# A change to a kernel

A Trainium2 kernel in Tile. Each change is traced through the code before it is run; then its result is given, and at the end why.

## The inputs

From the reference program:

~~~python
D_MODEL = 1024
BATCH = 1
SEQ = 512
DEPTH = 1
N_MEM = 256
N_BRANCH = 4
W_BRANCH = D_MODEL // 2
POOL_WINDOWS = (2, 4, 8, 16)
POOL_GROUP = W_BRANCH // len(POOL_WINDOWS)
DIL_GROUPS = ((128, 1), (512, 4), (2048, 16))
ATT_HEADS = 8
ATT_HEAD_DIM = W_BRANCH // ATT_HEADS
SSM_GROUP = 16
SSM_GROUPS = W_BRANCH // SSM_GROUP
SSM_STATE = 64
SGU_CHUNK = 128
SGU_GROUPS = 4
SGU_GROUP_DIM = W_BRANCH // SGU_GROUPS
X_HEADS = 4
X_HEAD_DIM = 128
D_FF = 4 * D_MODEL
REL_BUCKETS = 32
REL_MAX_DIST = 2048
EPS = 1e-6
NEG_INF = -1e30
N_ATT_COLS = 3 * len(DIL_GROUPS) * W_BRANCH
OFF_POOL = 0
OFF_ATT = OFF_POOL + W_BRANCH
OFF_SSM = OFF_ATT + N_ATT_COLS
OFF_SGU = OFF_SSM + W_BRANCH
OFF_GATE = OFF_SGU + 2 * W_BRANCH
IN_WIDTH = OFF_GATE + N_BRANCH * D_MODEL
kernel_name = 'hybrid_gated_parallel_mixer_block'
~~~

The reference program's inputs, by name, type and shape:

~~~text
x: float32 [1, 512, 1024]
mem: float32 [1, 256, 1024]
rel_bias: float32 [32, 24]
g_mix_pre: float32 [1, 1024]
g_mix_post: float32 [1, 1024]
w_in: float32 [1, 1024, 10752]
gate_b: float32 [1, 4, 1024]
pool_w: float32 [1, 4, 128, 128]
pool_scale: float32 [1, 512]
a_re: float32 [1, 32, 64]
a_im: float32 [1, 32, 64]
log_dt: float32 [1, 32]
b_re: float32 [1, 32, 64, 16]
b_im: float32 [1, 32, 64, 16]
c_re: float32 [1, 32, 16, 64]
c_im: float32 [1, 32, 16, 64]
d_skip: float32 [1, 512]
w_glu: float32 [1, 512, 512]
b_glu: float32 [1, 512]
sgu_ln_g: float32 [1, 512]
sgu_ln_b: float32 [1, 512]
w_s: float32 [1, 4, 128, 128]
b_s: float32 [1, 4, 128]
w_up: float32 [1, 4, 512, 1024]
w_out: float32 [1, 1024, 1024]
g_x_pre: float32 [1, 1024]
g_x_post: float32 [1, 1024]
g_mem: float32 [1, 1024]
w_cq: float32 [1, 1024, 512]
w_ckv: float32 [1, 1024, 1024]
w_co: float32 [1, 512, 1024]
g_ff_pre: float32 [1, 1024]
g_ff_post: float32 [1, 1024]
w_ff1: float32 [1, 1024, 4096]
w_ff2: float32 [1, 4096, 1024]
~~~

## The kernel

This version passes the check below. Parts that the changes do not touch are left out, as marked.

~~~python
from contextlib import ExitStack
import numpy as np
import concourse.bass as bass
import concourse.tile as tile
from concourse import mybir
from concourse._compat import with_exitstack
F32 = mybir.dt.float32
F32R = mybir.dt.float32r
AF = mybir.ActivationFunctionType
ALU = mybir.AluOpType
P = 128
T = 512
D = 1024
EPS = 1e-6
NEG = -1e30
HEADS = 8
NPAIR = 4
NST = 16
NPRE = 5
DILS = (1, 4, 16)
BANDS = (128, 128, 32)
OFF_POOL = 0
OFF_Q = 512
OFF_K = OFF_Q + 1536
OFF_V = OFF_K + 1536
OFF_SSM = 5120
OFF_SGU = OFF_SSM + 512
OFF_GATE = OFF_SGU + 1024
V_GMIX, V_GMEM, V_GATEB, V_POOLS, V_DSK, V_BGLU, V_ARE, V_AIM, V_LDT = 0, 8, 16, 48, 52, 56, 60, 76, 92
NV = 108
R_MIXPOST, R_XPRE, R_XPOST, R_FFPRE, R_FFPOST, R_LN, R_BS = range(7)
C_ID, C_TRI, C_CNT, C_SEL = 0, 128, 256, 320
NC_ = 320 + 256
INV2PI = float(np.float32(1.0 / (2.0 * np.pi)))
MAGIC = float(np.float32(1.5 * 2.0 ** 23))
# ... lines 36 to 38 left out
PI_LIM = float(np.float32(3.1415925))
HALF_PI = float(np.float32(np.pi / 2))
def chunk_order():
    o = [("L", "w_in", OFF_SSM), ("L", "w_in", OFF_SSM + 128), ("L", "w_in", OFF_POOL + 384), ("L", "w_in", OFF_POOL + 256)]
    o += [("L", "w_in", OFF_POOL + 128), ("L", "w_in", OFF_POOL)]
    o += [("R", "w_in", k, OFF_SGU + 512) for k in range(4)]
    o += [("L", "w_in", OFF_SGU + 128 * c) for c in range(4)]
    def gates(b):
        r = []
        for cp in range(4):
            r += [("L", "w_in", OFF_GATE + b * D + 128 * c) for c in (2 * cp, 2 * cp + 1)]
            r += [("U", "w_up", b, cp)]
        return r
    o += gates(0)
    o += [("L", "w_in", OFF_SSM + 256), ("L", "w_in", OFF_SSM + 384)]
    o += gates(3)
    for g in range(3):
        o += [("R", "w_in", k, OFF_V + 512 * g) for k in range(4)]
    for hp in range(NPAIR):
        for g in range(3):
            o += [("L", "w_in", OFF_Q + 512 * g + 128 * hp), ("L", "w_in", OFF_K + 512 * g + 128 * hp)]
    o += [("U", "w_glu", 0, cp) for cp in range(2)]
    o += gates(2)
    o += gates(1)
    early = [("P", "w_ff1", 128 * c) for c in range(NPRE)]
    for h in range(2):
        for k in range(4):
            o += [("R", "w_out", k, 512 * h)]
            if (h, k) in ((0, 1), (0, 2), (0, 3)):
                o += [early.pop(0)]
    o += [("L", "w_ckv", 128 * c) for c in range(4)]
    for k in range(4):
        o += [("R", "w_ckv", k, 512)]
        if k in (1, 3):
            o += [early.pop(0)]
    o += [("L", "w_cq", 128 * c) for c in range(4)]
    o += [("R", "w_co", k, 512 * h) for k in range(2) for h in range(2)]
# ... lines 76 to 78 left out
def host_chunk(w, d):
    if d[0] in "LP":
        return w[:, d[2]:d[2] + 128].reshape(8, 128, 128).transpose(1, 0, 2)
    if d[0] == "U":
        return w[d[2]][:, d[3] * 256:d[3] * 256 + 256].reshape(4, 128, 2, 128).transpose(1, 2, 0, 3)
    return w[d[2] * 256:d[2] * 256 + 256, d[3]:d[3] + 512].reshape(2, 128, 512).transpose(1, 0, 2)
@with_exitstack
def body(ctx: ExitStack, tc: tile.TileContext, xT, xn, memT, wch, vec, rows, cst, biasT, poolw, wsT, bst, cbd, out):
# ... lines 87 to 89 left out
    NGEN = 53
    WB = 6
    RB = 3
    LA = 3
    PER = 7
    NWARM = 12
    con = ctx.enter_context(tc.tile_pool(name="con", bufs=1))
    wraw = ctx.enter_context(tc.tile_pool(name="wraw", bufs=RB))
    whl = ctx.enter_context(tc.tile_pool(name="whl", bufs=WB))
    hp_ = ctx.enter_context(tc.tile_pool(name="hp", bufs=1))
    gen = ctx.enter_context(tc.tile_pool(name="gen", bufs=NGEN))
    sm = ctx.enter_context(tc.tile_pool(name="sm", bufs=24))
    ps = ctx.enter_context(tc.tile_pool(name="ps", bufs=8, space=bass.MemoryType.PSUM))
    act, dve, pool, pe, sp = nc.scalar, nc.vector, nc.gpsimd, nc.tensor, nc.sync
    def G(name, dt=F32, shape=None):
        return gen.tile(shape or [P, 512], dt, name=name, tag="g")
    def S(name, n=16, dt=F32):
        return sm.tile([P, n], dt, name=name, tag="s")
    def bank(name):
        return ps.tile([P, 512], F32, name=name, tag="b")
    def f32(a):
        return a.bitcast(F32)
    def acopy(o, i, scale=1.0):
        act.activation(out=o, in_=i, func=AF.Copy, scale=scale)
    def lo_of(lo, hi, src, scale=1.0):
        if isinstance(scale, float) and scale == 1.0:
            dve.tensor_sub(out=lo, in0=src, in1=f32(hi))
        else:
            dve.scalar_tensor_tensor(out=lo, in0=src, scalar=scale, in1=f32(hi), op0=ALU.mult, op1=ALU.subtract)
    fore, back = [], []
    def tick():
        pump()
        for q in (fore, back):
            for g in list(q):
                if next(g, "end") == "end":
                    q.remove(g)
    def later(g):
        fore.append(g)
    def now(g):
        if next(g, "end") != "end":
            fore.append(g)
    def finish(g):
        while g in fore or g in back:
            tick()
    def drain():
        while fore:
            tick()
    def split(hi, lo, src, scale=1.0):
        acopy(hi, src, scale)
        yield
        lo_of(lo, hi, src, scale)
        yield
    raws, queue, pre, at = [], [], [], [0, 0, 0, 0]
    def fetch():
        raw = wraw.tile([P, 1024], F32, name="wr", tag="wr")
        sp.dma_start(out=raw, in_=wch[at[0]])
        raws.append(raw)
        at[0] += 1
    def issue(parts=1):
        raw = raws.pop(0)
        if order[at[1]][0] == "P":
            pre.append([])
            for i in range(2):
                c = slice(512 * i, 512 * i + 512)
                hi, lo = G("ph", F32R), G("pl", F32R)
                acopy(hi, raw[:, c])
                dve.tensor_sub(out=lo, in0=raw[:, c], in1=f32(hi))
                pre[-1].append((hi, lo))
            at[1] += 1
            return
        hi = whl.tile([P, 1024], F32R, name="wh", tag="wh")
        lo = whl.tile([P, 1024], F32R, name="wl", tag="wl")
        for i in range(parts):
            c = slice(1024 * i // parts, 1024 * (i + 1) // parts)
            acopy(hi[:, c], raw[:, c])
            dve.tensor_sub(out=lo[:, c], in0=raw[:, c], in1=f32(hi[:, c]))
        queue.append((hi, lo))
        at[1] += 1
    def pump():
        if at[1] < len(order) and (order[at[1]][0] == "P" or len(queue) < min(LA, WB - at[3])):
            while len(raws) < 1:
                fetch()
            issue()
        while at[0] < min(len(order), at[1] + RB - 1):
            fetch()
    def chunk(*d, keep=0):
        while order[at[2]][0] == "P":
            at[2] += 1
        assert order[at[2]] == d, (order[at[2]], d)
        at[2] += 1
        at[3] = keep
        while not queue:
            pump()
        at[3] = keep + 1
        hi, lo = queue.pop(0)
        v, n = {"L": ("p (k c) -> p k c", {"k": 8}), "U": ("p (c k m) -> p c k m", {"c": 2, "k": 4}),
                "R": ("p (k c) -> p k c", {"k": 2})}[d[0]]
        return hi.rearrange(v, **n), lo.rearrange(v, **n)
    def mm3(o, lh, ll, rh, rl, start, stop):
        pe.matmul(out=o, lhsT=lh, rhs=rh, start=start, stop=False)
        pe.matmul(out=o, lhsT=lh, rhs=rl, start=False, stop=False)
        pe.matmul(out=o, lhsT=ll, rhs=rh, start=False, stop=stop)
    def proj(d, ah, al, n=T):
        wh, wl = chunk(*d)
        b = bank("pj")
        for k in range(8):
            mm3(b[:, :n], wh[:, k], wl[:, k], ah(k), al(k), k == 0, k == 7)
            if k == 3 and n == T:
                tick()
        tick()
        return b
    ct = con.tile([P, NC_], F32, name="ct")
    vt = con.tile([P, NV], F32, name="vt")
    ident = ct[:, C_ID:C_ID + 128]
    ones = con.tile([P, P], F32, name="ones")
    mhalf = con.tile([P, 16], F32, name="mhalf")
    mone = con.tile([P, 16], F32, name="mone")
    econ = con.tile([P, 16], F32, name="econ")
    selr = con.tile([8, 256], F32R, name="selr")
    gbh = con.tile([P, 32], F32, name="gbh")
    bgh = con.tile([P, 4], F32, name="bgh")
    hh = hp_.tile([P, 8, T], F32R, name="hh", tag="hh")
    hl = hp_.tile([P, 8, T], F32R, name="hl", tag="hl")
    def kth(t):
        return lambda k: t[:, k]
    def gx(k):
        return vt[:, V_GMIX + k:V_GMIX + k + 1]
    xk = [G("xk") for k in range(8)]
    xh = [G("xh", F32R) for k in range(8)]
    xl = [G("xl", F32R) for k in range(8)]
    sp.dma_start(out=vt, in_=vec)
    sp.dma_start(out=xk[0], in_=xT[:, 0])
    fetch()
    for k in range(1, 8):
        sp.dma_start(out=xk[k], in_=xT[:, k])
    for _ in range(2):
        fetch()
    sp.dma_start(out=ct, in_=cst)
    fetch()
    dve.memset(ones, 1.0)
    dve.memset(mhalf, -0.5)
    dve.memset(mone, -1.0)
    dve.memset(econ, float(np.float32(np.e)))
    wu = bank("wu")
    for _ in range(NWARM):
        pe.matmul(out=wu[:, 0:P], lhsT=ones, rhs=ones, start=True, stop=True)
    def xsplit(k):
        acopy(xh[k], xk[k], gx(k))
        lo_of(xl[k], xh[k], xk[k], gx(k))
    xsplit(0)
    issue(2)
    for k in range(1, 8):
        xsplit(k)
    issue()
    def rstd(o, ss, n, scale):
        v = S("var")
        dve.tensor_scalar(out=v[:, :n], in0=ss, scalar1=scale, scalar2=EPS, op0=ALU.mult, op1=ALU.add)
        pool.tensor_tensor(out=o, in0=v[:, :n], in1=mhalf[:, :n], op=ALU.pow)
    def sums(b, acc, nt):
        for i in range(nt):
            pe.matmul(out=b[:, i:i + 1], lhsT=acc[:, i * P:(i + 1) * P], rhs=ones[:, 0:1], start=True, stop=True)
    def spread(b, nt):
        rs = S("rs")
        rstd(rs[:, :nt], b[:, :nt], nt, 1.0 / D)
        dg = G("dg")
        for i in range(nt):
            dve.tensor_scalar(out=dg[:, i * P:(i + 1) * P], in0=ident, scalar1=rs[:, i:i + 1], scalar2=None, op0=ALU.mult)
        return dg
    def spread_mm(r, dg, nt):
        for i in range(nt):
            pe.matmul(out=r[:, i * P:(i + 1) * P], lhsT=ones, rhs=dg[:, i * P:(i + 1) * P], start=True, stop=True)
    mag = con.tile([P, NST], F32, name="mag")
    Mc = con.tile([P, NST, 9], F32, name="Mc")
    Ms = con.tile([P, NST, 9], F32, name="Ms")
    Cp = [G(f"Cp{i}", F32, [P, 8, 2, 32]) for i in range(2)]
    EC = G("EC", F32, [P, NST, 32])
    ES = G("ES", F32, [P, NST, 32])
    def ts(o, a, s1, op0, s2=None, op1=None):
        if s2 is None:
            pool.tensor_scalar(out=o, in0=a, scalar1=s1, scalar2=None, op0=op0)
        else:
            pool.tensor_scalar(out=o, in0=a, scalar1=s1, scalar2=s2, op0=op0, op1=op1)
    def tt(o, a, b, op):
        pool.tensor_tensor(out=o, in0=a, in1=b, op=op)
    MUL, ADD, SUB = ALU.mult, ALU.add, ALU.subtract
    def ssm_params():
        wk = G("wk", F32, [P, 32, 16])
        ids = iter(range(32))
        def N():
            return wk[:, next(ids)]
        are, aim, ldt = (vt[:, c:c + 16] for c in (V_ARE, V_AIM, V_LDT))
        lre, dt, a, th = N(), N(), N(), N()
        ts(lre, are, -1e-4, ALU.min)
        tt(dt, econ, ldt, ALU.pow)
        tt(a, lre, dt, MUL)
        tt(th, aim, dt, MUL)
        an = G("an", F32, [P, 3, 144])
        ang, kf, ab = an[:, 0], an[:, 1], an[:, 2]
        a3 = ang.rearrange("p (j l) -> p j l", l=9)
        for lv in range(9):
            ts(a3[:, :, lv], th, float(1 << lv), MUL)
        ts(kf, ang, INV2PI, MUL)
        ts(kf, kf, MAGIC, ADD)
        ts(kf, kf, -MAGIC, ADD)
        for c in (PI2_1, PI2_2, PI2_3):
            ts(ab, kf, -c, MUL)
            tt(ang, ang, ab, ADD)
        ts(ang, ang, PI_LIM, ALU.min, -PI_LIM, ALU.max)
        hs, ab0 = N(), N()
        ts(hs, a3[:, :, 0], 0.5, MUL)
        yield
        ts(ab, ang, 0.0, ALU.max, -1.0, MUL)
        ts(kf, ang, 0.0, ALU.min, HALF_PI, ADD)
        tt(ab, ab, kf, ADD)
        tt(mag, econ, a, ALU.pow)
        ac, p, m1, msk = N(), N(), N(), N()
        ts(ac, a, -0.25, ALU.max)
        ts(p, ac, 1.0 / 6, MUL, 1.0, ADD)
        for n in (5, 4, 3, 2):
            tt(p, p, ac, MUL)
            ts(p, p, 1.0 / n, MUL, 1.0, ADD)
        tt(p, p, ac, MUL)
        ts(m1, mag, -1.0, ADD)
        ts(msk, a, -0.25, ALU.is_gt)
        tt(p, p, m1, SUB)
        tt(p, p, msk, MUL)
        tt(m1, m1, p, ADD)
        den, t1, fre, fim = N(), N(), N(), N()
        tt(den, lre, lre, MUL)
        tt(t1, aim, aim, MUL)
        tt(den, den, t1, ADD)
        tt(den, den, mone, ALU.pow)
        yield
        act.activation(out=Ms.rearrange("p j l -> p (j l)"), in_=ang, func=AF.Sin)
        act.activation(out=Mc.rearrange("p j l -> p (j l)"), in_=ab, func=AF.Sin)
        act.activation(out=hs, in_=hs, func=AF.Sin)
        pool.memset(EC[:, :, 0:1], 1.0)
        pool.memset(ES[:, :, 0:1], 0.0)
        tmp = G("stmp", F32, [P, NST, 32])
        for lv in range(5):
            n = 1 << lv
            mc = Mc[:, :, lv:lv + 1].to_broadcast([P, NST, n])
            ms = Ms[:, :, lv:lv + 1].to_broadcast([P, NST, n])
            t_, u_ = tmp[:, :, 0:n], tmp[:, :, 16:16 + n]
            tt(t_, ES[:, :, 0:n], ms, MUL)
            tt(u_, EC[:, :, 0:n], ms, MUL)
            tt(EC[:, :, n:2 * n], EC[:, :, 0:n], mc, MUL)
            tt(ES[:, :, n:2 * n], ES[:, :, 0:n], mc, MUL)
            tt(EC[:, :, n:2 * n], EC[:, :, n:2 * n], t_, SUB)
            tt(ES[:, :, n:2 * n], ES[:, :, n:2 * n], u_, ADD)
        cm1, abre, abim = N(), N(), N()
        tt(cm1, hs, hs, MUL)
        ts(cm1, cm1, -2.0, MUL)
        tt(abre, mag, cm1, MUL)
        tt(abre, abre, m1, ADD)
        tt(abim, mag, Ms[:, :, 0], MUL)
        tt(fre, abre, lre, MUL)
        tt(t1, abim, aim, MUL)
        tt(fre, fre, t1, ADD)
        tt(fre, fre, den, MUL)
        tt(fim, abim, lre, MUL)
        tt(t1, abre, aim, MUL)
        tt(fim, fim, t1, SUB)
        tt(fim, fim, den, MUL)
        nfi = N()
        ts(nfi, fim, -1.0, MUL)
        for h in range(2):
            raw = G("craw", F32, [P, 8, 2, 32])
            sp.dma_start(out=raw, in_=cbd[:, 8 * h:8 * h + 8])
            fr, fi, ni = (v[:, 8 * h:8 * h + 8].unsqueeze(2).to_broadcast([P, 8, 32]) for v in (fre, fim, nfi))
            cr, ci, o = raw[:, :, 0], raw[:, :, 1], Cp[h]
            tp = G("ctmp", F32, [P, 8, 2, 32])
            tt(o[:, :, 0], cr, fr, MUL)
            tt(tp[:, :, 0], ci, fi, MUL)
            tt(o[:, :, 1], cr, ni, MUL)
            tt(tp[:, :, 1], ci, fr, MUL)
            tt(o, o, tp, SUB)
            yield
    u_t, ust, gy = {}, {}, {}
    def ssm_u(i, b, r=None):
        u = G("u")
        uh, ul = G("uh", F32R), G("ul", F32R)
        if r is None:
            acopy(u, b)
        else:
            dve.tensor_mul(out=u, in0=b, in1=r)
            yield
        acopy(uh, u)
        yield
        dve.tensor_sub(out=ul, in0=u, in1=f32(uh))
        u_t[i] = u
        yield
        for q in range(4):
            s = G("U", F32R, [96, 512])
            sl = slice(32 * q, 32 * q + 32)
            for n, v in enumerate((uh, ul, uh)):
                sp.dma_start(out=f32(s[32 * n:32 * n + 32]), in_=f32(v[sl]))
            ust[4 * i + q] = s
        yield
    hs_ = {}
    def ssm_tile(j):
# ... lines 391 to 393 left out
        C, Sn = G("tC"), G("tS")
        acopy(C[:, :32], EC[:, j])
        acopy(Sn[:, :32], ES[:, j])
        t1 = G("t1")
        bs = G("bs", F32R, [96, 2, 128])
        for lv in range(5, 9):
            n = 1 << lv
            mc, ms = Mc[:, j, lv:lv + 1], Ms[:, j, lv:lv + 1]
            acopy(t1[:, :n], Sn[:, :n], ms)
            acopy(t1[:, 256:256 + n], C[:, :n], ms)
            if lv == 6:
                acopy(bs, raw)
            yield
            dve.scalar_tensor_tensor(out=C[:, n:2 * n], in0=C[:, :n], scalar=mc, in1=t1[:, :n], op0=MUL, op1=SUB)
            dve.scalar_tensor_tensor(out=Sn[:, n:2 * n], in0=Sn[:, :n], scalar=mc, in1=t1[:, 256:256 + n], op0=MUL, op1=ADD)
            if lv == 6:
                dve.tensor_sub(out=bs[64:96], in0=raw[64:96], in1=f32(bs[64:96]))
            yield
        br, bi = bank("br"), bank("bi")
        U = ust.pop(j)
        pe.matmul(out=br, lhsT=bs[:, 0], rhs=U, start=True, stop=True)
        pe.matmul(out=bi, lhsT=bs[:, 1], rhs=U, start=True, stop=True)
        yield
        a, b_, c_, d_ = (G(n) for n in "abcd")
        dve.tensor_mul(out=a, in0=br, in1=C)
        dve.tensor_mul(out=d_, in0=br, in1=Sn)
        yield
        dve.tensor_mul(out=b_, in0=bi, in1=Sn)
        dve.tensor_mul(out=c_, in0=bi, in1=C)
        yield
        dve.tensor_add(out=a, in0=a, in1=b_)
        dve.tensor_sub(out=c_, in0=c_, in1=d_)
        yield
        m = mag[:, j:j + 1].to_broadcast([P, T])
        dve.tensor_tensor_scan(out=b_, data0=m, data1=a, initial=0.0, op0=MUL, op1=ADD)
        dve.tensor_tensor_scan(out=d_, data0=m, data1=c_, initial=0.0, op0=MUL, op1=ADD)
        yield
        e_ = G("e")
        dve.tensor_mul(out=a, in0=b_, in1=C)
        dve.tensor_mul(out=c_, in0=b_, in1=Sn)
        yield
        dve.tensor_mul(out=e_, in0=d_, in1=Sn)
        dve.tensor_mul(out=d_, in0=d_, in1=C)
        yield
        dve.tensor_sub(out=a, in0=a, in1=e_)
        dve.tensor_add(out=c_, in0=c_, in1=d_)
        yield
        hs_[j] = (a, c_)
        if q < 3:
            return
        yield
        yield
        y = bank("y")
        for r in range(2):
            for n in range(4):
                pe.matmul(out=y[32 * n:32 * n + 32], lhsT=Cp[i // 2][:, (4 * i + n) % 8, r], rhs=hs_[4 * i + n][r],
                          start=r == 0, stop=r == 1, tile_position=(0, 32 * n))
        for n in range(4):
            hs_.pop(4 * i + n)
        yield
        t = G("ys")
        dve.scalar_tensor_tensor(out=t, in0=u_t.pop(i), scalar=vt[:, V_DSK + i:V_DSK + i + 1], in1=y, op0=MUL, op1=ADD)
        yield
        g = G(f"gy{i}")
        act.activation(out=g, in_=t, func=AF.Gelu_apprx_tanh)
        gy[i] = g
        yield
    def ssm():
        live, wait = [], 0
        j = 0
        while j < NST or live:
            if j < NST and wait <= 0 and j in ust:
                live.append(ssm_tile(j))
                j += 1
                wait = PER
            wait -= 1
            for g in list(live):
                if next(g, "end") == "end":
                    live.remove(g)
            yield
    def branch():
        return [G(f"bh{k}", F32R) for k in range(4)], [G(f"bl{k}", F32R) for k in range(4)]
    pw = G("pw", F32, [P, 4, 128])
    pa = branch()
    def pool_group(g, b, r=None):
        w = 2 << g
        s0 = G("p0")
        if r is None:
            acopy(s0, b)
        else:
            dve.tensor_mul(out=s0, in0=b, in1=r)
        yield
        cur, sh = s0, 1
        while sh < w:
            nx = G("p1")
            dve.tensor_add(out=nx[:, sh:], in0=cur[:, sh:], in1=cur[:, :T - sh])
            acopy(nx[:, :sh], cur[:, :sh])
            cur, sh = nx, sh * 2
            yield
        p = G("pp")
        dve.scalar_tensor_tensor(out=p, in0=cur, scalar=1.0 / w, in1=s0, op0=MUL, op1=SUB)
        dve.tensor_mul(out=cur[:, :16], in0=cur[:, :16], in1=ct[:, C_CNT + 16 * g:C_CNT + 16 * g + 16])
        yield
        dve.tensor_sub(out=p[:, :16], in0=cur[:, :16], in1=s0[:, :16])
        for _ in range(6):
            yield
        o = bank("po")
        pe.matmul(out=o, lhsT=pw[:, g], rhs=p, start=True, stop=True)
        yield
        yield from split(pa[0][g], pa[1][g], o, vt[:, V_POOLS + g:V_POOLS + g + 1])
    def first(i):
        wh, wl = chunk(*order[i])
        b = bank(f"f{i}")
        for k in range(8):
            mm3(b, wh[:, k], wl[:, k], xh[k], xl[k], k == 0, k == 7)
            if k == 3 and i > 0:
                tick()
        if i > 0:
            tick()
        return b
    def start():
        acc = [G("acc"), G("acc")]
        for k in range(8):
            sq = acc[k] if k < 2 else G("sq")
            act.activation(out=sq, in_=xk[k], func=AF.Square)
            if k > 1:
                dve.tensor_add(out=acc[k % 2], in0=acc[k % 2], in1=sq)
            if k == 3:
                issue()
        dve.tensor_add(out=acc[0], in0=acc[0], in1=acc[1])
        yield
        yield
        sb = bank("ssq")
        sums(sb, acc[0], 4)
        dg = spread(sb, 4)
        next(params)
        yield
        r = bank("rb")
        spread_mm(r, dg, 4)
        R = G("R")
        acopy(R, r)
        hk = []
        for k in range(9):
            if k < 8:
                hk.append(G("hk"))
                dve.scalar_tensor_tensor(out=hk[k], in0=xk[k], scalar=gx(k), in1=R, op0=MUL, op1=MUL)
                acopy(hh[:, k], hk[k])
            if k:
                lo_of(hl[:, k - 1], hh[:, k - 1], hk[k - 1])
            if k in (3, 6):
                yield
        back.append(params)
        later(ssm_u(0, fb[0], R))
        yield
        later(ssm_u(1, fb[1], R))
        yield
        later(pool_group(3, fb[2], R))
        acopy(selr, ct[0:8, C_SEL:C_SEL + 256])
        yield
        later(pool_group(2, fb[3], R))
        yield
    params = ssm_params()
    next(params)
    st_gen = start()
    fb = [None] * 4
    fb[0] = first(0)
    next(st_gen)
    sp.dma_start(out=pw, in_=poolw)
    back.append(st_gen)
    for i in (1, 2, 3):
        fb[i] = first(i)
    dve.tensor_scalar(out=gbh, in0=vt[:, V_GATEB:V_GATEB + 32], scalar1=0.5, scalar2=None, op0=MUL)
    dve.tensor_scalar(out=bgh, in0=vt[:, V_BGLU:V_BGLU + 4], scalar1=0.5, scalar2=None, op0=MUL)
    finish(st_gen)
    finish(params)
    back.append(ssm())
    def row(r, n=D, off=0):
        t = [G("row") for _ in range(n // 512)]
        for i, x in enumerate(t):
            sp.dma_start(out=x, in_=rows[r, off + 512 * i:off + 512 * i + 512].partition_broadcast(P))
        return t
    for g in (1, 0):
        later(pool_group(g, proj(("L", "w_in", OFF_POOL + 128 * g), kth(hh), kth(hl))))
    ln = row(R_LN)
    bs_row = row(R_BS, 512)[0]
    wsm = G("wsm", F32, [P, 4, 128])
    sp.dma_start(out=wsm, in_=wsT)
    vf = {}
    def seg(a, i):
        return lambda k: a[:, k, P * i:P * i + P]
    def stride4(a, r):
        return lambda k: a[:, k].rearrange("p (l r) -> p r l", r=4)[:, r]
    def natural(descs, cols, sink):
        banks, n = [None] * len(cols), len(descs)
        for c, d in enumerate(descs):
            wh, wl = chunk(*d)
            for i, (ah, al) in enumerate(cols):
                if c == 0:
                    banks[i] = bank("nat")
                for kk in range(2):
                    k = 2 * c + kk
                    mm3(banks[i], ah(k), al(k), wh[:, kk], wl[:, kk], k == 0, k == 2 * n - 1)
                if i % 2 == 1:
                    tick()
                if c == n - 1:
                    later(sink(i, banks[i]))
    def sgu_v(i, b):
        v = G(f"vf{i}")
        act.activation(out=v, in_=b, func=AF.Gelu_apprx_tanh)
        yield
        st, mv, rs = S("st"), S("mv"), S("rs")
        dve.bn_stats(out=st[:, :6], in_=v)
        dve.bn_aggr(out=mv[:, :2], in_=st[:, :6])
        yield
        rstd(rs[:, :1], mv[:, 1:2], 1, 1.0)
        dve.scalar_tensor_tensor(out=v, in0=v, scalar=mv[:, 0:1], in1=ln[0], op0=SUB, op1=MUL)
        yield
        dve.scalar_tensor_tensor(out=v, in0=v, scalar=rs[:, 0:1], in1=ln[1], op0=MUL, op1=ADD)
        vf[i] = v
        yield
    natural([("R", "w_in", k, OFF_SGU + 512) for k in range(4)], [(seg(hh, i), seg(hl, i)) for i in range(4)], sgu_v)
    tri = ct[:, C_TRI:C_TRI + 128]
    dve.tensor_mul(out=wsm, in0=wsm, in1=tri.unsqueeze(1).to_broadcast([P, 4, 128]))
    da = branch()
    def sgu_u(c, b):
        ug = G("ug")
        act.activation(out=ug, in_=b, func=AF.Gelu_apprx_tanh)
        yield
        while len(vf) < 4:
            yield
        for _ in range(5):
            yield
        sv = bank("sv")
        for i in range(4):
            pe.matmul(out=sv[:, P * i:P * i + P], lhsT=vf[i][:, P * c:P * c + P], rhs=wsm[:, c], start=True, stop=True)
        yield
        t = G("svt")
        dve.tensor_add(out=t.rearrange("p (n t) -> p n t", n=4), in0=sv.rearrange("p (n t) -> p n t", n=4),
                       in1=bs_row[:, P * c:P * c + P].unsqueeze(1).to_broadcast([P, 4, P]))
        yield
        dve.tensor_mul(out=t, in0=t, in1=ug)
        yield
        yield from split(da[0][c], da[1][c], t)
    for c in range(4):
        later(sgu_u(c, proj(("L", "w_in", OFF_SGU + 128 * c), kth(hh), kth(hl))))
    merged = {}
    def gates(bi, br, last=None):
        bh, bl = br
        for cp in range(4):
            gt = {}
            def gate(c, b):
                gt[c] = G("gt")
                act.activation(out=gt[c], in_=b, func=AF.Tanh, scale=0.5, bias=gbh[:, 8 * bi + c:8 * bi + c + 1])
                yield
            def up(c, b, gt):
                if c not in merged:
                    merged[c] = G(f"mg{c}")
                    dve.scalar_tensor_tensor(out=merged[c], in0=gt[c], scalar=1.0, in1=b, op0=ADD, op1=MUL)
                    yield
                    return
                dve.scalar_tensor_tensor(out=gt[c], in0=gt[c], scalar=1.0, in1=b, op0=ADD, op1=MUL)
                yield
                dve.tensor_add(out=merged[c], in0=merged[c], in1=gt[c])
                yield
                if last:
                    yield from last(c)
            for c in (2 * cp, 2 * cp + 1):
                later(gate(c, proj(("L", "w_in", OFF_GATE + bi * D + 128 * c), kth(hh), kth(hl))))
            wh, wl = chunk("U", "w_up", bi, cp)
            for cc in range(2):
# ... lines 664 to 666 left out
                tick()
                later(up(2 * cp + cc, b, gt))
    gates(0, pa)
    for i in (2, 3):
        later(ssm_u(i, proj(("L", "w_in", OFF_SSM + 128 * i), kth(hh), kth(hl))))
    gates(3, da)
    V = {}
    for g in range(3):
        def sink(i, b, g=g):
            t = G(f"V{g}{i}")
            V[g, i] = t
            acopy(t, b)
            yield
        natural([("R", "w_in", k, OFF_V + 512 * g) for k in range(4)],
                [(seg(hh, i), seg(hl, i)) if g == 0 else (stride4(hh, i), stride4(hl, i)) for i in range(4)], sink)
    att = {}
    def attention(hp, q, k, bias):
# ... lines 684 to 687 left out
        def qk(i):
            lo = 0 if i else 128
            s = slice(P * i, P * i + P)
            for h in range(2):
                Lt[2 * i + h] = bank("L")
            for g in range(3):
                for h in range(2):
                    e = slice(64 * h, 64 * h + 64)
                    L = Lt[2 * i + h]
                    if g == 0:
                        pe.matmul(out=L[:, lo:256], lhsT=q[0][e, s], rhs=k[0][e, P * (i - 1) + lo:P * i + P], start=True, stop=True)
                    else:
                        pe.matmul(out=L[:, 128 + 128 * g:256 + 128 * g], lhsT=q[g][e, s], rhs=k[g][e, s], start=True, stop=True)
        def parts(u):
            h, i = units[u]
            for st, sl in ((stA, slice(0 if i else 128, 256)), (stB, slice(256, 512))):
                yield sl, st[:, 4 * i + h:4 * i + h + 1], st[:, 4 * i + 2 + h:4 * i + 3 + h]
        def mx(u):
            L, Pm = Lt.pop(u), G("Pm")
            Pt[u] = Pm
            for sl, nm, _ in parts(u):
                dve.tensor_tensor_reduce(out=Pm[:, sl], in0=L[:, sl], in1=bias[units[u][0]][:, sl], scale=-1.0, scalar=1e38,
                                         op0=ADD, op1=ALU.min, accum_out=nm)
        def ex(u):
            Pm = Pt[u]
            for sl, nm, s in parts(u):
                act.activation(out=Pm[:, sl], in_=Pm[:, sl], func=AF.Exp, scale=-1.0, bias=nm, accum_out=s)
        def tr(u):
            Pm = Pt.pop(u)
            b = PTb[u] = bank("PT")
            for s in range(0 if units[u][1] else 128, 512, 128):
                pe.transpose(out=b[:, s:s + 128], in_=Pm[:, s:s + 128], identity=ident)
        def ev(u):
            lo = 0 if units[u][1] else 128
            b, o = PTb.pop(u), G("PTs")
            PTt[u] = o
            if u % 2:
                dve.tensor_copy(out=o[:, lo:], in_=b[:, lo:])
            else:
                acopy(o[:, lo:], b[:, lo:])
        def pv(i):
            if i == 0:
                o_["A"], o_["B"] = bank("oA"), bank("oB")
            o = [PTt.pop(2 * i + h) for h in range(2)]
            s = slice(P * i, P * i + P)
            for n, (O, v) in enumerate((("A", (0, i - 1)), ("A", (0, i)), ("B", (1, i)), ("B", (2, i)))):
                if n == 0 and i == 0:
                    continue
                for h in range(2):
                    e = slice(64 * h, 64 * h + 64)
                    cs = slice(128 * hp + 64 * h, 128 * hp + 64 * h + 64)
                    pe.matmul(out=o_[O][e, s], lhsT=V[v][:, cs], rhs=o[h][:, 128 * n:128 * n + 128],
                              start=n == 0 or n == 2 or (n == 1 and i == 0), stop=n % 2 == 1)
        for t in range(8 + 5):
            if t >= 6 and t % 2 == 0:
                pv((t - 6) // 2)
            for n, step in ((4, ev), (3, tr), (2, ex), (1, mx)):
                if 0 <= t - n < 8:
                    step(t - n)
            if t < 8 and t % 2 == 0:
                qk(t // 2)
            yield
# ... lines 750 to 765 left out
        A = stA.rearrange("p (i c) -> p i c", c=4)
        B = Bs.rearrange("p (i c) -> p i c", c=4)
# ... lines 768 to 770 left out
        z3 = z.rearrange("p (g i c) -> p g i c", g=2, c=2)
        tt(nM, A[:, :, 0:2], B[:, :, 0:2], SUB)
        ts(nM, nM, 0.0, ALU.min)
        tt(nM, nM, B[:, :, 0:2], ADD)
        tt(e4[:, :, 0], nM, A[:, :, 0:2], SUB)
        tt(e4[:, :, 1], nM, B[:, :, 0:2], SUB)
        yield
        act.activation(out=e, in_=e, func=AF.Exp)
        tt(z3[:, 0], e4[:, :, 0], A[:, :, 2:4], MUL)
        tt(z3[:, 1], e4[:, :, 1], B[:, :, 2:4], MUL)
        tt(z3[:, 0], z3[:, 0], z3[:, 1], ADD)
        tt(z[:, 0:8], z[:, 0:8], mone[:, 0:8], ALU.pow)
        tt(e4[:, :, 0], e4[:, :, 0], z3[:, 0], MUL)
# ... lines 784 to 789 left out
        yield
        lo_of(w4[:, :, 1], w4[:, :, 0], e3)
        yield
        yield
# ... lines 794 to 797 left out
        wr = G("wr", F32R, [8, 512])
        acopy(wr, x3[0:8])
        yield
        rA, rB = bank("rA"), bank("rB")
        pe.matmul(out=rA, lhsT=selr[:, 0:128], rhs=wr, start=True, stop=True)
        pe.matmul(out=rB, lhsT=selr[:, 128:256], rhs=wr, start=True, stop=True)
        yield
        dve.tensor_mul(out=oAs, in0=oAs, in1=rA)
# ... lines 806 to 810 left out
    def qk_in(o, n, b, g, sc):
        t = G("qk")
        o[n] = t
        if g == 0:
            acopy(t, b, sc)
        else:
            acopy(t.rearrange("c (r p) -> c p r", r=4), b.rearrange("c (p r) -> c p r", r=4), sc)
        yield
    for hp in range(NPAIR):
        bias = []
        for h in range(2):
            t = G("bias")
            sp.dma_start(out=t, in_=biasT[2 * hp + h])
            bias.append(t)
        q, k = {}, {}
        for g in range(3):
            for o, off, sc in ((q, OFF_Q, 0.125), (k, OFF_K, 1.0)):
                later(qk_in(o, g, proj(("L", "w_in", off + 512 * g + 128 * hp), kth(hh), kth(hl)), g, sc))
        def run(hp=hp, q=q, k=k, bias=bias):
            yield
            yield
            yield from attention(hp, q, k, bias)
        back.append(run())
    while len(gy) < 4:
        tick()
    ga = branch()
    for i in range(4):
        later(split(ga[0][i], ga[1][i], gy[i]))
    tick()
    tick()
    ca = branch()
    def glu(c, b):
        t = G("gl")
        act.activation(out=t, in_=b, func=AF.Tanh, scale=0.5, bias=bgh[:, c:c + 1])
        yield
        dve.scalar_tensor_tensor(out=t, in0=t, scalar=1.0, in1=gy[c], op0=ADD, op1=MUL)
        yield
        yield from split(ca[0][c], ca[1][c], t, 0.5)
    for cp in range(2):
        wh, wl = chunk("U", "w_glu", 0, cp)
        for cc in range(2):
# ... lines 852 to 854 left out
            tick()
            later(glu(2 * cp + cc, b))
    gates(2, ca)
    while back:
        tick()
    ba = branch()
    for i in range(4):
        later(split(ba[0][i], ba[1][i], att[i]))
    tick()
    tick()
    mh = [G(f"mh{k}", F32R, [P, 2, 256]) for k in range(4)]
    ml = [G(f"ml{k}", F32R, [P, 2, 256]) for k in range(4)]
    def memk(t):
        return lambda k: t[k // 2][:, k % 2]
    def memseg(t, i):
        return lambda k: t[k // 2][:, k % 2, P * i:P * i + P]
    def mem_norm():
        mk = []
        for kp in range(4):
            t = G("mk", F32, [P, 2, 256])
            sp.dma_start(out=t, in_=memT[:, 2 * kp:2 * kp + 2])
            mk.append(t)
        yield
        sqs = []
        for kp in range(4):
            sq = G("msq", F32, [P, 2, 256])
            act.activation(out=sq, in_=mk[kp], func=AF.Square)
            sqs.append(sq)
            if kp % 2:
                yield
# ... lines 885 to 899 left out
        R = G("R")
        acopy(R[:, :256], r[:, :256])
        yield
        for k in range(8):
            m = mk[k // 2][:, k % 2]
            dve.scalar_tensor_tensor(out=m, in0=m, scalar=vt[:, V_GMEM + k:V_GMEM + k + 1], in1=R[:, :256], op0=MUL, op1=MUL)
            if k % 2:
                yield
                acopy(mh[k // 2], mk[k // 2])
                yield
                lo_of(ml[k // 2], mh[k // 2], mk[k // 2])
        yield
    mem_gen = mem_norm()
    back.append(mem_gen)
    mgh = [G(f"mgh{c}", F32R) for c in range(8)]
    mgl = [G(f"mgl{c}", F32R) for c in range(8)]
# ... lines 916 to 923 left out
    def rstd2(rs, s):
        tt(s[:, 2:3], s[:, 0:1], s[:, 1:2], ADD)
        ts(s[:, 2:3], s[:, 2:3], 1.0 / D, MUL, EPS, ADD)
        tt(rs[:, 0:1], s[:, 2:3], mhalf[:, 0:1], ALU.pow)
    def half0(i, b, g_post):
        ssd[i] = S("ss")
        yg[i] = G("yg")
        sq = G("sqj")
        act.activation(out=sq, in_=b, func=AF.Square, accum_out=ssd[i][:, 0:1])
        dve.tensor_mul(out=yg[i], in0=b, in1=g_post[0])
        yield
    def norm1(i, b, g_post):
        s, rs = ssd[i], S("rs")
        sq = G("sqj")
        act.activation(out=sq, in_=b, func=AF.Square, accum_out=s[:, 1:2])
        y1 = G("yg1")
        dve.tensor_mul(out=y1, in0=b, in1=g_post[1])
        rstd2(rs, s)
        yield
        for h, y in enumerate((yg.pop(i), y1)):
            dve.scalar_tensor_tensor(out=x_t[i, h], in0=y, scalar=rs[:, 0:1], in1=x_t[i, h], op0=MUL, op1=ADD)
    def next_h(i, b, g_post, g_pre, th, tl, slack):
        yield from norm1(i, b, g_post)
        yield
        ss, rs = S("ss"), S("rs")
        for h in range(2):
            sq = G("sqj")
            act.activation(out=sq, in_=x_t[i, h], func=AF.Square, accum_out=ss[:, h:h + 1])
        rstd2(rs, ss)
        yield
        hn = []
        for h in range(2):
            t = G("hn")
            dve.scalar_tensor_tensor(out=t, in0=x_t[i, h], scalar=rs[:, 0:1], in1=g_pre[h], op0=MUL, op1=MUL)
            hn.append(t)
        for _ in range(slack):
            yield
        bs = []
        for h in range(2):
            b = bank("ht")
            for k in range(4):
                pe.transpose(out=b[:, P * k:P * k + P], in_=hn[h][:, P * k:P * k + P], identity=ident)
            bs.append(b.rearrange("p (k t) -> p k t", k=4))
        yield
        sl = [(slice(None), slice(4 * h, 4 * h + 4), slice(P * i, P * i + P)) for h in range(2)]
# ... lines 969 to 973 left out
    h2h = hp_.tile([P, 8, T], F32R, name="h2h", tag="hh")
    h2l = hp_.tile([P, 8, T], F32R, name="h2l", tag="hl")
    gpost, gpre = row(R_MIXPOST), row(R_XPRE)
    def lk(t, i):
        return lambda k: t[k][:, P * i:P * i + P]
    natural([("R", "w_out", k, 0) for k in range(4)], [(lk(mgh, i), lk(mgl, i)) for i in range(4)], lambda i, b: half0(i, b, gpost))
    ng, nb = [], [None] * 4
    def out_mm(i, c, w):
        if c == 0:
            nb[i] = bank("nat")
        for kk in range(2):
            k = 2 * c + kk
            mm3(nb[i], lk(mgh, i)(k), lk(mgl, i)(k), w[0][:, kk], w[1][:, kk], k == 0, k == 7)
# ... lines 987 to 992 left out
    held = [chunk("R", "w_out", 2 + c, 512, keep=c) for c in range(2)]
# ... lines 994 to 1000 left out
    def kT_in(c, b):
        acopy(kT[c // 2][:, c % 2], b[:, :256])
        yield
# ... lines 1004 to 1007 left out
    def vm_in(i, b):
        t = G(f"vm{i}")
        vm[i] = t
        acopy(t, b)
        yield
# ... lines 1013 to 1015 left out
    def cross(c, s, b):
# ... lines 1017 to 1021 left out
        L = bank("cL")
# ... lines 1023 to 1050 left out
        hs = slice(256 * s, 256 * s + 256)
# ... lines 1052 to 1056 left out
        held = [chunk("L", "w_cq", 256 * cp + 128 * c, keep=c) for c in range(2)]
# ... lines 1058 to 1070 left out
    h3h = hp_.tile([P, 8, T], F32R, name="h3h", tag="hh")
    h3l = hp_.tile([P, 8, T], F32R, name="h3l", tag="hl")
    gpost, gpre = row(R_XPOST), row(R_FFPRE)
    ng = []
    held = []
# ... lines 1076 to 1095 left out
    NF = 4
    f, fsp = {}, {}
    def ff_in(c, b):
        r, t = G("fr"), G(f"f{c}")
        act.activation(out=r, in_=b, func=AF.Relu)
        yield
        dve.tensor_mul(out=t, in0=r, in1=b)
        yield
        if c < NF:
            fsp[c] = G(f"fh{c}", F32R), G(f"fl{c}", F32R)
            yield from split(*fsp[c], t)
        else:
            f[c] = t
# ... lines 1109 to 1123 left out
    fh = hp_.tile([P, 8, T], F32R, name="fh", tag="hh")
    fl = hp_.tile([P, 8, T], F32R, name="fl", tag="hl")
    drain()
    done_ = [0]
    def ring(upto):
        while done_[0] < min(64, 2 * upto):
            k = done_[0]
            if k % 32 >= NF:
                acopy(fh[:, k % 8], f[k % 32])
                lo_of(fl[:, k % 8], fh[:, k % 8], f[k % 32])
            done_[0] += 1
    def fk(n, k, i):
        t = fsp[k][n] if k < NF else (fh, fl)[n][:, k % 8]
        return t[:, P * i:P * i + P]
# ... lines 1138 to 1151 left out
    held = [chunk("R", "w_ff2", 12 + c, 512, keep=c) for c in range(4)]
# ... lines 1153 to 1164 left out
def _buckets(n):
    exact = 16
    nf = np.maximum(n, 1).astype(np.float32)
    large = exact + (np.log(nf / exact) / np.log(2048 / exact) * (32 - exact)).astype(np.int32)
    large = np.minimum(large, 31)
    return np.where(n < exact, n, large).astype(np.int32)
# ... lines 1171 to 1180 left out
    def cols(v):
        return v.reshape(-1, P).T
# ... lines 1183 to 1228 left out
def kernel(**inputs):
# ... lines 1230 to 1234 left out
    for k, v in arrays.items():
        feed["in_" + k] = v
        args[k] = nc.dram_tensor("in_" + k, v.shape, F32, kind="ExternalInput").ap()
    out = nc.dram_tensor("out_0_dram", (T, D), F32, kind="ExternalOutput").ap()
# ... lines 1239 to 1243 left out
~~~

## The check

Each version is built for the chip and then run in the instruction-level simulator with its race detector on. The run must end, and the outputs must be finite and agree with the reference within bounds. A version can fail by a data race, a semaphore race, a deadlock, NaN or inf, wrong values, a read of memory that it has not written, or a refusal by the build. The simulator fills memory that was never written with NaN and refuses most reads of bytes that still belong to an earlier tile. Tile gives a tile its slot at its first write; tiles of one tag take their slots in the order in which the code first writes them, while other ready work may be reordered; a deadlock over slots is found when the kernel is built. The race detector takes semaphore waits and drains, with what follows from them, as order. Queue order serves between TensorE's matmuls and transposes, except in the row-tile case below; on another engine it does not order a compute instruction's write after an earlier compute instruction's read, whatever the distance. It also counts as data races, when nothing orders them, two engines on one PSUM bank and 32-partition quadrant, reads included; two matmuls from different row tiles of one tiling mode into one bank and quadrant; and two Pool instructions in which different Q7 cores both read or both write the same 16 partitions, the cores being counted from each operand's start partition. A wait on an engine's compute instruction covers its earlier compute instructions. Most reads of SBUF or PSUM bytes last written under another tensor's name are refused, padding included.

## Change 1, to the kernel above

~~~diff
--- before.py
+++ after.py
@@ -240,7 +240,7 @@
     issue(2)
     for k in range(1, 8):
         xsplit(k)
-    issue()
+    issue(2)
     def rstd(o, ss, n, scale):
         v = S("var")
         dve.tensor_scalar(out=v[:, :n], in0=ss, scalar1=scale, scalar2=EPS, op0=ALU.mult, op1=ALU.add)
@@ -475,13 +475,10 @@
         return [G(f"bh{k}", F32R) for k in range(4)], [G(f"bl{k}", F32R) for k in range(4)]
     pw = G("pw", F32, [P, 4, 128])
     pa = branch()
-    def pool_group(g, b, r=None):
+    def pool_group(g, b, r):
         w = 2 << g
         s0 = G("p0")
-        if r is None:
-            acopy(s0, b)
-        else:
-            dve.tensor_mul(out=s0, in0=b, in1=r)
+        dve.tensor_mul(out=s0, in0=b, in1=r)
         yield
         cur, sh = s0, 1
         while sh < w:
@@ -523,6 +520,7 @@
         dve.tensor_add(out=acc[0], in0=acc[0], in1=acc[1])
         yield
         yield
+        yield
         sb = bank("ssq")
         sums(sb, acc[0], 4)
         dg = spread(sb, 4)
@@ -532,35 +530,44 @@
         spread_mm(r, dg, 4)
         R = G("R")
         acopy(R, r)
-        hk = []
-        for k in range(9):
-            if k < 8:
-                hk.append(G("hk"))
-                dve.scalar_tensor_tensor(out=hk[k], in0=xk[k], scalar=gx(k), in1=R, op0=MUL, op1=MUL)
-                acopy(hh[:, k], hk[k])
-            if k:
-                lo_of(hl[:, k - 1], hh[:, k - 1], hk[k - 1])
-            if k in (3, 6):
+        yield
+        hk = {}
+        def h_(k):
+            hk[k] = G("hk")
+            dve.scalar_tensor_tensor(out=hk[k], in0=xk[k], scalar=gx(k), in1=R, op0=MUL, op1=MUL)
+            acopy(hh[:, k], hk[k])
+        def l_(k):
+            lo_of(hl[:, k], hh[:, k], hk.pop(k))
+        now(ssm_u(0, fb[0], R))
+        h_(0)
+        yield
+        now(ssm_u(1, fb[1], R))
+        h_(1)
+        l_(0)
+        back.append(params)
+        yield
+        for k in (2, 4, 6):
+            h_(k)
+            l_(k - 1)
+            h_(k + 1)
+            l_(k)
+            yield
+        l_(7)
+        acopy(selr, ct[0:8, C_SEL:C_SEL + 256])
+        for i in range(2, 6):
+            while fb[i] is None:
                 yield
-        back.append(params)
-        later(ssm_u(0, fb[0], R))
-        yield
-        later(ssm_u(1, fb[1], R))
-        yield
-        later(pool_group(3, fb[2], R))
-        acopy(selr, ct[0:8, C_SEL:C_SEL + 256])
-        yield
-        later(pool_group(2, fb[3], R))
-        yield
+            now(pool_group(5 - i, fb[i], R))
+            yield
     params = ssm_params()
     next(params)
     st_gen = start()
-    fb = [None] * 4
+    fb = [None] * 6
     fb[0] = first(0)
     next(st_gen)
     sp.dma_start(out=pw, in_=poolw)
     back.append(st_gen)
-    for i in (1, 2, 3):
+    for i in range(1, 6):
         fb[i] = first(i)
     dve.tensor_scalar(out=gbh, in0=vt[:, V_GATEB:V_GATEB + 32], scalar1=0.5, scalar2=None, op0=MUL)
     dve.tensor_scalar(out=bgh, in0=vt[:, V_BGLU:V_BGLU + 4], scalar1=0.5, scalar2=None, op0=MUL)
@@ -572,8 +579,6 @@
         for i, x in enumerate(t):
             sp.dma_start(out=x, in_=rows[r, off + 512 * i:off + 512 * i + 512].partition_broadcast(P))
         return t
-    for g in (1, 0):
-        later(pool_group(g, proj(("L", "w_in", OFF_POOL + 128 * g), kth(hh), kth(hl))))
     ln = row(R_LN)
     bs_row = row(R_BS, 512)[0]
     wsm = G("wsm", F32, [P, 4, 128])
~~~

### Trace

1. Hunks, in order.
 (a) `issue()` becomes `issue(2)` for weight chunk 1: one `wh`/`wl` pair, filled in two halves.
 (b) `pool_group(g, b, r)` loses its default and the `acopy` path.
 (c) `start()` gains a third yield before `bank("ssq")`.
 (d) After `acopy(R, r)`, the `hh`/`hl` build is rewritten as `h_`/`l_`, `ssm_u` and `pool_group` start through `now`, `params` joins `back` at an earlier place in that build, and four pool groups start here.
 (e) `fb` has 6 entries and `first` runs for 1..5.
 (f) The two `proj` calls for pool groups 1 and 0 go. Tags touched: "b" (8 banks), "g" (53 slots), "wh"/"wl", and the tiles `hh`, `hl`, `selr`.

2. Hunk (a). With parts=2 the slices are 0:512 and 512:1024, which together cover all 1024 columns. Each half has its `acopy` and `tensor_sub` from the same raw. Chunk 1 has type "L", so the "P" branch is not taken. Closed.

3. Does any caller omit `r`? The printed calls were the two removed ones and those in `start()`, and the new one is `now(pool_group(5 - i, fb[i], R))`. None omits it.

4. Are the pool groups paired with the right columns? `chunk_order` begins SSM, SSM+128, POOL+384, POOL+256, POOL+128, POOL, so indices 2..5 carry groups 3, 2, 1, 0, and `5 - i` gives the same. `first(i)` calls `chunk(*order[i])`, and `at[2]` equals i at that moment because calls run 0..5 in order; the assert holds. After them the next consumer is `natural` with ("R","w_in",k,OFF_SGU+512), which is order[6..9]. Closed.

5. Are the values of groups 1 and 0 the same? `first` multiplies by `xh`, `xl`, the split of x times `gx`, without the rms factor. `dve.tensor_mul(out=s0, in0=b, in1=r)` multiplies by R, which holds the token's rstd along the free axis on every partition. The product equals the projection of normalised h. It has one PSUM input and one SBUF input, which VectorE may take.

6. The `hh`/`hl` build by hand. First: `h_(0)`; then `h_(1)`, `l_(0)`. k=2: `h_(2)`, `l_(1)`, `h_(3)`, `l_(2)`. k=4: `h_(4)`, `l_(3)`, `h_(5)`, `l_(4)`. k=6: `h_(6)`, `l_(5)`, `h_(7)`, `l_(6)`. Then `l_(7)`. Every k is written once in both tiles, and each `hk.pop(k)` follows its `h_(k)`. The first matmul reader of `hh` is now `natural`, after `finish(st_gen)`. Closed.

7. Tick schedule of `st_gen`. `next(st_gen)` reaches yield 1. `first(1)` ticks twice, to yields 2 and 3. `first(2)` at k=3 does ssq, spread and `next(params)`; its end tick does rb and R. `first(3)`: k=3 starts `ssm_u(0)` and `h_(0)`; its end starts `ssm_u(1)` and appends `params`. `first(4)` does the k=2 and k=4 trips. `first(5)` at k=3 does k=6; its end tick, called T0, does `l_(7)`, `selr` and pool group 3. `fb[2]` is set by then. Does a generator read an unset `fb`? fb[0] and fb[1] returned before `first(3)`; fb[3] and fb[4] are set at T0; `fb[5]` is set when `first(5)` returns, before T3. `while fb[i] is None` guards the rest.

8. Could `params` be advanced wrongly? It had two `next` calls before being appended at the end of `first(3)`. Its third resume is at `first(4)` k=3, reading `vt`, written long before, with `cbd` loaded inside it. It ends by `first(5)` k=3. `finish(params)` then does no tick, and `ssm()` starts at T5 with `EC`, `Ms`, `Cp` written. `now` does not re-enter a running generator.

9. PSUM early on, in code order: wu, f0, f1, f2, ssq, rb, f3, f4, f5. wu is finished by the warm-up. f0 is read last at `first(3)` k=3, f1 at its end, and ssq and rb at `first(2)`. At f5 the live ones are f2, f3, f4, f5. Four of eight.

10. PSUM later is the suspicious place: four pool groups start at T0..T3 with 4, 3, 2, 1 window passes. Group 3: passes T1..T4, `p` at T5, the subtraction at T6, six yields, `po` at T12. Group 0: s0 at T3, one pass T4, `p` T5, also T12. All four banks `po` come in one tick. What else is live there? `finish(st_gen)` uses T1..T4. `natural` ticks twice per chunk: T5, T6 through T11, T12. Sink 0 is queued before T11, so its Gelu reads nat0 at T11. At T12 `fore` runs the pool groups first, with nat1, nat2, nat3 live: 3+4 = 7. Sinks 1 and 2 then read nat1 and nat2.

11. Do the SSM banks push that past eight? `ssm_tile(0)` starts at T5 and passes eight printed yields before `bank("br")`, so br and bi come at T13 or later; lines 391 to 393 are left out and could only delay them. At T13: four po, pj of the first `sgu_u` projection, br and bi, nat3 having been read in `fore`: 7. During that projection before the tick: four po, nat3, pj: 6. T14 runs `lo_of` and ends the po banks. Never nine; no cycle over "b".

12. "g" slots. Densest early point, `first(5)` k=3: xh and xl 16, xk 2, hk 2, wk 1, craw/ctmp 2, Cp, EC, ES 4, pw, R 2, u 2, the second uh/ul 2, U 8: about 41 of 53. Near T5: EC, ES, Cp 4, pw 1, R 0 after T3, u 2, U 8, rows and wsm 4, SSM tile 5, pool groups 3 each 12: about 36. Later `pa` replaces dead pool tiles. Fits.

13. Orderings. PSUM reads by VectorE and matmul writes are in distinct banks or the same tile, and Tile emits all semaphores. The PSUM page of the Trainium skill says any two engines on one bank and quadrant collide; two live tiles do not share a bank here. `selr` is written by ScalarE from `ct`, loaded earlier, and read only in attention. R's last read is pool group 0 at T3, as a live "g" tile. `pw` is loaded by DMA before `first(1)`.

14. Weighing. Nothing found leads to a failure. The riskiest access is the simultaneous `po` banks at T12, closed by `act.activation(out=v, in_=b, func=AF.Gelu_apprx_tanh)` having freed nat0 at T11 and by the SSM tile reaching its banks only at T13. The forecast is that the check passes; the residual risk is a miscounted slot.

Verdict before the run: it passes the check (chance of passing: 88 in 100).

### Result

The version deadlocked.

~~~text
DeadlockException: Deadlock detected!
Tile qk_3515 (needed by I-3516, InstActivation from kernel.py::113) is waiting for a slot of tag 'g' of pool 'gen' (bufs=53); all of that tag's slots are held by Cp1_180, Pm_3493, U_1929, V00_2612, V01_2630, V02_2632, V03_2658, V10_2797, V11_2815, V12_2817, V13_2844, V20_2982, V21_3001, V22_3003, V23_3042, a_3064, a_3246, a_3420, b_3421, bias_3019, bias_3021, bias_3313, bias_3315, bs_3366, c_3066, c_3248, c_3422, d_3423, gy0_1765, gy1_2491, gy2_3163, mg0_1257, mg1_1299, mg2_1417, mg3_1443, mg4_1564, mg5_1589, mg6_1711, mg7_1745, qk_3092, qk_3143, qk_3189, qk_3244, qk_3291, qk_3336, qk_3388, qk [cut]
Tile wr_3669 (needed by I-3670, InstDMACopy from kernel.py::145) is waiting for a slot of tag 'wr' (without tag= or offset=, a tile's tag is its name) of pool 'wraw' (bufs=3); all of that tag's slots are held by wr_3449, wr_3513, wr_3586.
If the tiles on a line above must be live at the same time, raise bufs= for their tag or give some of them another tag.
  line 1244, in kernel: with tile.TileContext(nc) as tc:
~~~

## Trying a fix

All 53 slots of tag "g" are held when `qk_3515`, likely the third of head pair 1, needs one; the list is cut. The change moves the projections of pool groups 1 and 0, four ticks, ahead of `back.append(ssm())`, so the SSM lags four ticks. From its start, head pair 1 begins after tick 104, and tile 15 starts at tick 106. At tick 111 tile 14 still has `a_3420` to `d_3423`, tile 15 has `bs_3366` and `U_1929`, and the C, Sn, `t1` and u tiles are likely in the cut part. The steps that would free these are written after the `qk` tile; tiles of tag "g" take their slots in the order of their first writes, so later first writes wait behind it on any engine, and `tc.manual_schedule()` has each engine issue its instructions in the order written, so those steps stay behind the stuck work. The `wr` wait follows. A repair must restore the four ticks; starting `ssm()` before `finish(st_gen)` does so without more slots or a denser `PER`.

~~~diff
--- before.py
+++ after.py
@@ -572,7 +572,7 @@
     dve.tensor_scalar(out=gbh, in0=vt[:, V_GATEB:V_GATEB + 32], scalar1=0.5, scalar2=None, op0=MUL)
     dve.tensor_scalar(out=bgh, in0=vt[:, V_BGLU:V_BGLU + 4], scalar1=0.5, scalar2=None, op0=MUL)
-    finish(st_gen)
     finish(params)
     back.append(ssm())
+    finish(st_gen)
     def row(r, n=D, off=0):
         t = [G("row") for _ in range(n // 512)]
~~~

`params` has ended at `first(5)`, so `finish(params)` ticks nothing and T1 to T4 now step the SSM. At tick 111 it stands where the passing kernel had it, about seven "g" tiles fewer. Early on, tile 0 adds about four "g" tiles beside `xh`, `xl` and the pool groups, near 49 of 53 at worst. Its banks come at T9 and are read by T11, before the four `po` at T12. A miscount in left-out lines remains the main risk. Chance of passing: 86 in 100.

The patched version passed the check.

The run confirms that starting `ssm()` before `finish(st_gen)` cures the deadlock for the check; the patched version was not run on a chip. All of change 1 stays, with no added slots. The estimates of 49 and seven tiles went unmeasured, and what the cut part of the list holds was inferred, with some lines of the kernel left out. "A repair must restore the four ticks" is too strong: the requirement is that live "g" tiles fit the slots.

## Why change 1 failed

The check's rule and `tc.manual_schedule()` decide together: tiles of one tag take their slots in the order in which the code first writes them, and each engine issues its instructions in the order written, so a write that finds no free slot holds back every later tile of its tag and everything written after it on its engine, the work that would free slots included. Before the change, the two pool `proj` calls after `back.append(ssm())` let tile 15 start at tick 102 on the same count, in head pair 0; after it, tile 15 starts at tick 106, in head pair 1.

On a chip. The build stops while the instructions are being ordered, so no program exists and nothing reaches a chip.

The trace in hindsight. Step 12 failed. It summed "g" only around `first(5)` and near T5, then wrote "Fits". The densest point lies far later, although the edit is in the start-up.

Steps 4 to 6 treated the removed `proj` calls only as a matter of data, and step 8 noted that `ssm()` starts at T5 without asking how many ticks the old code gave it before `natural`. The lead lost there carries through to tile 15, because tiles start at a fixed spacing.

The loops from `natural` on give 92 ticks before the head pairs, and `hs_[j] = (a, c_)`, `V[g, i] = t`, `merged` and `bias` show what stays live there. Counting these at head pair 1 would have exposed the place under suspicion.

Steps 10 and 11, on PSUM, examined a tag that the message does not name; step 14 wrongly ranked it as the riskiest.

To carry over. When an edit moves ticking work across the start of a background generator in a kernel with one shared slot tag, recount how late that generator ends and sum the slots where its tail meets the heaviest later phase.
